# A change to a kernel

A Trainium2 kernel in raw Bass. Each change is traced through the code before it is run; then its result is given, and at the end why.

## The inputs

From the reference program:

~~~python
D_MODEL = 1024
BATCH = 1
SEQ = 256
DEPTH = 2
F32 = jnp.float32
RMS_EPS = 1e-6
NEG = -1e30
N_ATTN_HEADS = 8
ATTN_HEAD_DIM = 64
ATTN_WIDTH = N_ATTN_HEADS * ATTN_HEAD_DIM
REL_BUCKETS = 32
REL_MAX_DIST = 1024
SSD_HEADS = 24
SSD_HEAD_DIM = 64
SSD_INNER = SSD_HEADS * SSD_HEAD_DIM
SSD_GROUPS = 4
SSD_STATE = 128
SSD_CONV = 4
SSD_CHUNK = 128
SSD_XBC = SSD_INNER + 2 * SSD_GROUPS * SSD_STATE
SWA_KV_HEADS = 2
SWA_WINDOW = 128
SWA_BLOCK = 128
GDN_HEADS = 12
GDN_HEAD_DIM = 128
GDN_INNER = GDN_HEADS * GDN_HEAD_DIM
GDN_CONV = 4
GDN_CHUNK = 64
MOBA_BLOCK = 256
MOBA_TOPK = 3
MOBA_QBLOCK = 128
FFN_DIM = 2816
FFN_CONV = 3
MIX_WIDTH = SSD_INNER + ATTN_WIDTH
AB_SIZES = (SSD_INNER, SSD_XBC, SSD_HEADS, ATTN_WIDTH, SWA_KV_HEADS * ATTN_HEAD_DIM, SWA_KV_HEADS * ATTN_HEAD_DIM)
AB_COLS = sum(AB_SIZES)
AB_SPLITS = tuple(int(v) for v in np.cumsum(AB_SIZES)[:-1])
CD_COLS = sum(CD_SIZES)
CD_SPLITS = tuple(int(v) for v in np.cumsum(CD_SIZES)[:-1])
~~~

## The kernel

This version passes the check below. Parts that the changes do not touch are left out, as marked.

~~~python
from contextlib import ExitStack
import numpy as np
import concourse.bass as bass
from concourse import mybir
F32 = mybir.dt.float32
F32R = mybir.dt.float32r
ACT = mybir.ActivationFunctionType
ALU = mybir.AluOpType
AX = mybir.AxisListType
ds = bass.ds
P = 128
D_MODEL, SEQ = 1024, 256
DT = D_MODEL // P
NB = SEQ // P
AH, AD = 8, 64
SSD_H, SSD_P, SSD_G = 24, 64, 4
HPG = SSD_H // SSD_G
GH, GD, GC = 12, 128, 64
# ... lines 19 to 48 left out
for _name, _n in (("ident", 128), ("ident_wrap", 64), ("ones", 128), ("triu", 128), ("triu_chunk", 128), ("same_chunk", 128),
                  ("reverse", 128), ("keep", 128), ("keep_chunk", 64), ("level", LEVELS * 64),
# ... lines 51 to 53 left out
def constants():
# ... lines 55 to 60 left out
    put("triu", p <= f)
# ... lines 62 to 64 left out
    put("keep", np.where(f >= p, -NEG, NEG))
# ... lines 66 to 86 left out
def build(nc, w_dram, ada_dram, x_dram, prm_dram, row_dram, cst_dram, bucket_dram, rel_dram, scratch, out_dram):
    with ExitStack() as ctx:
        sem = lambda name: ctx.enter_context(nc.semaphore(name))
# ... lines 90 to 101 left out
        KB = 1024
        x = sb("x", [P, NB, D_MODEL])
# ... lines 104 to 134 left out
        y_junk = sb("y_junk", [P, NB, 2, 512], at=arena)
        x_junk = sb("x_junk", [P, NB, D_MODEL], at=arena)
        yr = sb("yr", [P, DT, SEQ], at=arena)
        yn = sb("yn", [P, NB, 2, 512], at=arena + 8 * KB)
        diag = sb("diag", [P, NB, P], at=arena + 22 * KB)
# ... lines 140 to 153 left out
        att_v = sb("att_v", [P, NB, 512], at=at_lo + 8 * KB)
        biases = (sb("bias0", [P, AH, SEQ], at=arena + 48 * KB), sb("bias1", [P, AH, SEQ], at=at_hi + 14 * KB))
        hankels = (sb("hankel0", [P, AH, SEQ], at=arena + 20 * KB), sb("hankel1", [P, AH, SEQ], at=at_hi))
        xs_tok = sb("xs_tok", [P, NB, 1536], at=arena + 20 * KB)
        b_tok = sb("b_tok", [P, SSD_G, P], at=arena + 32 * KB)
        cb = sb("cb", [P, NB, SSD_G, P], at=arena + 48 * KB)
        h_in = sb("h_in", [P, 1536], at=arena + 52 * KB)
        xd = sb("xd", [P, 1536], at=arena + 58 * KB)
        lmat = sb("lmat", [P, 2, 4, P], at=arena + 64 * KB)
        mmat = sb("mmat", [P, 2, 4, P], at=arena + 68 * KB)
# ... lines 164 to 169 left out
        NS = NB * GH
        v_tok = sb("v_tok", [P, NB, GH, GD], at=arena + 48 * KB)
        k_tok = sb("k_tok", [P, NB, GH, GD], at=arena + 36 * KB)
# ... lines 173 to 185 left out
        o_tok = sb("o_tok", [P, NB, GH, GD], at=extra)
        o_sq = sb("o_sq", [P, 3, 4, GD], at=at_hi + 8 * KB)
        o_t = sb("o_t", [P, 3, 4, P], at=arena)
        PB = [ctx.enter_context(nc.psum_tensor(f"proj{i}", [P, 512], F32)) for i in range(4)]
        AB = [ctx.enter_context(nc.psum_tensor(f"acc{i}", [P, 512], F32)) for i in range(4)]
        BANKS = PB + AB
        ada_ps = AB[3]
        def C(name, a=0, n=None, p0=0, p1=P):
            n = n or 128
            return cst[p0:p1, CST[name] + a:CST[name] + a + n]
        EPS = cst[:, CST["eps"]:CST["eps"] + 1]
        acc = lambda k: AB[k // 2][:, (k % 2) * SEQ:(k % 2 + 1) * SEQ]
        y_bank = lambda a, b: AB[2 * b + a]
        tile_at = lambda k: 18 + k if k < 4 else k - 4
        in_landed = [sem(f"in_landed{i}") for i in range(5)]
        bias_vec_stored, hankel_landed, out_stored = sem("bias_vec_stored"), sem("hankel_landed"), sem("out_stored")
        w_landed = [sem(f"w_landed{i}") for i in range(4)]
        ada_landed = [sem(f"ada_landed{i}") for i in range(8)]
        w_rounded, w_split, w_used = sem("w_rounded"), sem("w_split"), sem("w_used")
        ada_rows_mm, ada_copied = sem("ada_rows_mm"), sem("ada_copied")
        ada_terms, ada_added, mods_read = sem("ada_terms"), sem("ada_added"), sem("mods_read")
        act_step, dve_step = sem("act_step"), sem("dve_step")
        rel_ones, prm_turned, prm_ready, c_ready = (sem(n) for n in ("rel_ones", "prm_turned", "prm_ready", "c_ready"))
        vec_mm, vec_copied, hankel_mm, bias_ready = (sem(n) for n in ("vec_mm", "vec_copied", "hankel_mm", "bias_ready"))
        gain_made, g_spread, g_copied = (sem(n) for n in ("gain_made", "g_spread", "g_copied"))
        y_first, y_sqd, y_part, y_root, y_scaled, x_ready = (
            sem(n) for n in ("y_first", "y_sqd", "y_part", "y_root", "y_scaled", "x_ready"))
        x_sq, x_part, x_root, x_diag, x_turned, h_plain, h_scaled, h_rounded, h_ready = (
            sem(n) for n in ("x_sq", "x_part", "x_root", "x_diag", "x_turned", "h_plain", "h_scaled", "h_rounded", "h_ready"))
        z_silu = sem("z_silu")
        dt_read, conv_first, conv_taps, conv_done = (sem(n) for n in ("dt_read", "conv_first", "conv_taps", "conv_done"))
        copied = sem("copied")
        dt_copied, dt_turned, v0_copied, v0_turned = (sem(n) for n in ("dt_copied", "dt_turned", "v0_copied", "v0_turned"))
        up_first, up_taps, gelu_done, prod_done, g_rounded, g_ready = (
            sem(n) for n in ("up_first", "up_taps", "gelu_done", "prod_done", "g_rounded", "g_ready"))
        s_scored, s_biased, s_max, s_exp, s_norm = (sem(n) for n in ("s_scored", "s_biased", "s_max", "s_exp", "s_norm"))
        s_turned, s_copied, s_out, s_rounded, s_ready = (
            sem(n) for n in ("s_turned", "s_copied", "s_out", "s_rounded", "s_ready"))
# ... lines 224 to 231 stand in the diff
            sem(n) for n in ("q_sqd", "q_summed", "q_read", "k_sqd", "k_root", "k_scaled"))
        v_turned, v_copied, k_turned, k_copied = (sem(n) for n in ("v_turned", "v_copied", "k_turned", "k_copied"))
        g_cum_mm, g_cum, g_tail, g_tot = (sem(n) for n in ("gdn_cum_mm", "gdn_cum", "gdn_tail", "gdn_total"))
        g_decay_mm, g_diff, g_decay, g_gram_mm, g_gram = (
            sem(n) for n in ("gdn_decay_mm", "gdn_diff", "gdn_decay", "gdn_gram_mm", "gdn_gram"))
        i_off, i_y_mm, i_y, i_z_mm, i_zt_mm, i_inv = (
            sem(n) for n in ("inv_off", "inv_y_mm", "inv_y", "inv_z_mm", "inv_zt_mm", "inv_done"))
        g_scaled = sem("gdn_scaled")
        c_ks_mm, c_resid, c_tr_mm, c_vnew, c_o_mm, c_o, c_u_mm, c_state = (
            sem(n) for n in ("scan_ks_mm", "scan_resid", "scan_tr_mm", "scan_vnew", "scan_o_mm", "scan_o", "scan_u_mm", "scan_state"))
        o_ms = sem("o_ms")
        zeroed, resid_zeroed = sem("zeroed"), sem("resid_zeroed")
        o_sqd, o_root, o_scaled, o_turned, o_mixed, o_rounded = (
            sem(n) for n in ("o_sqd", "o_root", "o_scaled", "o_turned", "o_mixed", "o_rounded"))
        o_split = sem("o_split")
        freed = {}
        totals = {}
        for name, (n0, cnt) in PARTS.items():
            key = {"dt": (dt_read, 1), "conv": (conv_taps, 3), "up": (up_taps, 2)}.get(name[:-1], (copied, 1))
            if name[:-1] in ("out", "down"):
                continue
            for n in range(n0, n0 + cnt):
                at = totals.get(name[:-1] if key[1] > 1 else str(key[0]), 0) + key[1]
                totals[name[:-1] if key[1] > 1 else str(key[0])] = at
                freed[n] = (key[0], at, key[1])
        def bank_id(n):
            name = next(q for q, (n0, cnt) in PARTS.items() if n0 <= n < n0 + cnt)
# ... lines 259 to 262 left out
        before = {n: max((m for m in freed if m < n and bank_id(m) == bank_id(n)), default=None) for n in freed}
# ... lines 264 to 284 left out
        quad_rows = lambda i: (PB[2 - i % 2] if i < 4 else PB[3] if i > 6 else PB[2] if i == 5 else AB[3])[:, P * (i % 2 + 1):P * (i % 2 + 2)]
# ... lines 286 to 288 left out
        def S(name, a=0, n=48, p0=0, p1=P):
            names.setdefault(name, len(names))
            assert len(names) <= 34
            return small[p0:p1, names[name], a:a + n]
        NORM_AT = {"y_ms": 0, "y_part": 4, "y_rms": 6, "y_inv": 8, "x_ms": 10, "x_rms": 12, "x_inv": 14, "root_table": 16, "x_part": 17}
        M = lambda name, a, n: S("norm", NORM_AT[name] + a, n)
        def bc(ap, *shape):
            return ap.broadcast_to(list(shape))
        def one(ap):
            return ap.rearrange("p (a t) -> p a t", a=1)
        last_copy = {q: freed[PARTS[q][0] + PARTS[q][1] - 1][1] for q in ("k0", "v0", "z0", "k1", "v1", "z1")}
        O_BANK = (AB[3], PB[2])
        Y_BANK = (AB[2], AB[3], PB[2])
        POSTS = ("out0", "down0", "out1", "down1")
        G_BANKS = ((PB[0], PB[1]), (PB[1], PB[3]), (PB[0], PB[3]), (PB[1], PB[3]))
        G_ROWS = (g_low, g_low, g_high, g_low)
        ADA_BANK = {"down0": PB[0], "q1": PB[3], "k1": PB[3],
                    "v1": PB[3], "out1": PB[1], "down1": PB[2]}
# ... lines 307 to 318 left out
        V_BANK = (PB[0], PB[1])
        OUT_STEPS = [(g, b) for g in range(GH // 4) for b in range(NB)]
        GRAM_BANK = (AB[0], AB[1], AB[3], PB[3], PB[0], PB[3])
        SCAN_O = (PB[1], AB[0], AB[1])
# ... lines 323 to 434 left out
        def _(pe):
            def mm(out, a, b, start=True, stop=True):
                return pe.matmul(out, a, b, start=start, stop=stop, skip_group_check=True)
            def ada_quad(i):
# ... lines 439 to 442 left out
                for k in range(8):
                    for j in range(4):
                        last = mm(quad_rows(i)[32 * j:32 * j + 32, :], bc(c_cols[:, k:k + 1], P, 32), ada_slots(4 * i + j)[0][:, 0, k],
                                  k == 0, k == 7)
                last.then_inc(ada_rows_mm, 1)
            def ada_turn(i):
                pe.wait_ge(ada_copied, i + 1)
                mm(PB[3][:, 4 * i:4 * i + 4], ada_rows[:, i % 2], cst[:, CST["ident"]:CST["ident"] + P:32]).then_inc(ada_added, 4)
            def ada_sums(m, bank):
                p = ada_group(m)
                pe.wait_ge(ada_terms, 8 * p + 8)
                for q in range(len(ADA_GROUPS[p])):
                    last = mm(bank[:, m + q:m + q + 1], ada_buffer(p)[:, q], C("ones", 0, 1))
# ... lines 456 to 478 left out
            def turn_dt(layer):
                bank = banks[PARTS[f"dt{layer}"][0]]
                pe.wait_ge(dt_copied, layer + 1)
                for b in range(NB):
                    last = mm(bank[:, SEQ + 24 * b:SEQ + 24 * b + 24], dt_rows[:, b * P:b * P + P], C("ident", 0, 24))
# ... lines 484 to 509 left out
            def project_values(some):
                n0, cnt = PARTS["v1"]
                for k in some:
# ... lines 513 to 516 left out
                    for a in range(2):
# ... lines 518 to 520 left out
                        for p_, (u, v) in enumerate(((hi, h_hi), (hi, h_lo), (lo, h_hi))):
                            for b in range(NB):
# ... lines 523 to 526 left out
            def accumulate(post, some):
                name = POSTS[post]
                n0, cnt = PARTS[name]
                for k in some:
# ... lines 531 to 535 left out
                    for a in range(2):
                        pe.wait_ge(w_split, 2 * n + a + 1)
                        hi, lo = (w.rearrange("p a b -> p (a b)") for w in w_half(n, a)[:2])
                        for b in range(NB):
# ... lines 540 to 549 left out
            def spread_gain(post):
                layer, which = post // 2, 2 * (post % 2) + 1
                pe.wait_ge(gain_made, 4 * layer + which + 1)
                for k in range(DT):
                    last = mm(G_BANKS[post][k // 4][:, (k % 4) * P:(k % 4) * P + P], bc(gain[:, layer, which, k:k + 1], P, P), C("ident"))
# ... lines 555 to 562 left out
            def column_sums(out, tile, col, start, stop):
                for b in range(NB):
# ... lines 565 to 582 left out
            def attention(layer):
# ... lines 584 to 589 left out
                for h in range(AH):
# ... lines 591 to 595 left out
                    mm(AB[h % 3][:, SEQ:SEQ + P], q_[:, 0:P], k_[:, 0:P]).then_inc(s_scored, 1)
# ... lines 597 to 651 left out
            def ssd_outputs(n):
                b, h0 = n // 6, 4 * (n % 6)
                pe.wait_ge(d_mmat, n + 1)
                if n >= 3:
                    pe.wait_ge(d_y, n - 2)
# ... lines 657 to 663 left out
                last.then_inc(d_y_mm, 1)
            def ssd():
# ... lines 666 to 687 left out
                mm(PB[2][:, 48:72], C("ones"), S("da", 0, 24)).then_inc(d_cum_mm, 1)
# ... lines 689 to 693 left out
                pe.wait_ge(d_cum, 1)
                pe.wait_ge(d_item, 13)
                def decay_rows(n):
                    b, h0 = n // 6, 4 * (n % 6)
                    if n >= 2:
                        pe.wait_ge(d_decay, n - 1)
# ... lines 700 to 702 left out
                    last.then_inc(d_decay_mm, 1)
# ... lines 704 to 716 left out
                pe.wait_ge(d_y, 12)
# ... lines 718 to 795 left out
            def gdn():
# ... lines 797 to 873 left out
                for n, (g, b) in enumerate(OUT_STEPS):
# ... lines 875 to 879 left out
                    for q in range(4):
                        last = mm(PB[1 + n % 3][:, q * P:q * P + P], o_tok[:, b, 4 * g + q], C("ident", GC, P))
# ... lines 882 to 885 left out
            for g in range(PRM_G):
                last = pe.transpose(PB[g // 4][:, (g % 4) * P:(g % 4 + 1) * P], prm_rows[:, g, :], C("ident"))
# ... lines 888 to 898 left out
            for v in range(2):
                last = mm(PB[2 * v][0:AH, 0:384], rel[0:33, :], bucket[0:33, v, :])
# ... lines 901 to 962 left out
        def _(act):
            chain = [0]
            def link(ins):
                chain[0] += 1
                ins.then_inc(act_step, 1)
                act.wait_ge(act_step, chain[0])
# ... lines 969 to 1009 left out
            def conv(layer):
                dst, base = convs[layer], layer * XBC_T
                cnt = (XBC_T, GQ_T)[layer]
                def first(k, i, j, ps):
                    w = prm[:, ds(PRM[f"conv{layer}_w"] + 3 * cnt + k, 1)]
                    b = prm[:, ds(PRM["conv0_b"] + k, 1)] if layer == 0 else 0.0
                    act.activation(dst[:, ds(k, 1), :], one(ps), ACT.Identity, bias=b, scale=w).then_inc(conv_first, 1)
# ... lines 1017 to 1021 left out
            def up(layer):
                base = 2 * FT * layer
                def first(k, i, j, ps):
# ... lines 1025 to 1028 left out
                    act.activation((yv if half else yg)[:, s], ps, ACT.Identity, bias=b, scale=w).then_inc(up_first, 1)
# ... lines 1030 to 1047 left out
            def post_norm(post):
                end = 2 * sum(PARTS[POSTS[post]])
                def square(a, b):
                    act.activation(y_junk[:, b, a], y_bank(a, b)[:, :], ACT.Square, scale=D_MODEL ** -0.5,
                                   accum_out=M("y_ms", 2 * a + b, 1)).then_inc(y_sqd, 1)
                def root(b):
                    act.wait_ge(y_sqd, 4 * post + 3 + b)
                    act.wait_ge(y_part, post + 1)
                    act.activation(M("y_rms", b, 1), M("y_ms", 2 + b, 1), ACT.Sqrt, bias=M("y_part", b, 1)).then_inc(y_root, 1)
# ... lines 1057 to 1066 left out
            def mean_squares(norm):
                for b in range(NB):
# ... lines 1069 to 1073 left out
                    act.activation(x_junk[:, b, 0:w], x[:, b, 0:w], ACT.Square, scale=D_MODEL ** -0.5, accum_out=M("x_ms", b, 1)).then_inc(x_sq, 1)
# ... lines 1075 to 1077 left out
                    act.activation(M("x_rms", b, 1), M("x_ms", b, 1), ACT.Sqrt, bias=M("x_part", 0, 1) if w == 512 else EPS).then_inc(x_root, 1)
            def pre_norm(norm, first_unit):
# ... lines 1080 to 1088 left out
                for k in range(DT):
# ... lines 1090 to 1092 left out
                    if m % 2 == 0:
                        act.activation(h_hi[:, k], acc(k), ACT.Identity, bias=shift, scale=g).then_inc(h_rounded, 1)
                        act.activation(yr[:, k], acc(k), ACT.Identity, bias=shift, scale=g).then_inc(h_plain, 1)
# ... lines 1096 to 1101 left out
            def attention(layer):
                n8 = AH * layer
                act.wait_ge(s_max, layer + 1)
                for h in range(AH):
                    if layer and h == 4:
                        stream("v1", some=(3,))
                        act.wait_ge(w_used, 2 * (PARTS["v1"][0] + 4))
                        for b in range(NB):
                            act.activation(att_v[:, b], V_BANK[b][:, :], ACT.Copy).then_inc(copied, 2)
                        act.wait_ge(s_max, 3)
                    act.activation(scores[:, h, 0:SEQ], scores[:, h, 0:SEQ], ACT.Exp, bias=S("neg_max", h, 1),
                                   accum_out=S("prob_sum", h, 1)).then_inc(s_exp, 1)
                    act.activation(scores[:, h, SEQ:384], scores[:, h, SEQ:384], ACT.Exp, bias=S("neg_max", 8 + h, 1),
# ... lines 1115 to 1119 left out
                if layer == 0:
                    act.activation(S("sink_exp", 0, 16), S("sink_exp", 0, 16), ACT.Exp).then_inc(s_exp, 1)
# ... lines 1122 to 1127 left out
                for h in range(AH):
# ... lines 1129 to 1131 left out
                    act.activation(probs_t[:, h % 4], AB[h % 3][:, 0:384], ACT.Copy).then_inc(s_copied, 1)
# ... lines 1133 to 1144 left out
            def gates(layer):
# ... lines 1146 to 1148 left out
                act.activation(S("e", 0, n), S("abs", 0, n), ACT.Exp, scale=-1.0).then_inc(gate_exp, 1)
                act.activation(S("a", 0, heads), rows[:, ROW[f"a_log{layer}"]:ROW[f"a_log{layer}"] + heads], ACT.Exp).then_inc(gate_exp, 1)
                act.activation(S("be", 0, 24), S("bx", 0, 24), ACT.Exp, scale=-1.0).then_inc(gate_exp, 1)
                act.wait_ge(gate_ln, layer + 1)
                act.activation(S("ln", 0, n), S("u", 0, n), ACT.Ln).then_inc(gate_exp, 1)
            def copy_z(k, i, j, ps):
                act.activation(zs[:, k], ps, ACT.Copy).then_inc(copied, 1)
            def z_to_silu(k, i, j, ps):
                act.activation(zs1[:, k], ps, ACT.Silu).then_inc(copied, 1)
            def silu_z():
                act.wait_ge(copied, last_copy["z0"])
                for g in range(4):
                    act.activation(zs[:, 3 * g:3 * g + 3], zs[:, 3 * g:3 * g + 3], ACT.Silu).then_inc(z_silu, 1)
            def ssd():
                flat = lambda ap: ap.rearrange("p a b -> p (a b)")
                def item(m, dst, width=512):
                    act.wait_ge(d_item_mm, m + 1)
                    act.activation(dst, AB[m % 4][:, 0:width], ACT.Copy).then_inc(d_item, 1)
                gates(0)
                for m in range(6):
                    item(m, xs_tok[:, m // 3, 512 * (m % 3):512 * (m % 3) + 512])
                item(6, flat(b_tok[:, :, :]))
                ada_copy(8)
                for b in range(NB):
                    item(7 + b, flat(cb[:, b]))
                act.wait_ge(d_cum, 1)
                act.activation(S("tail", 0, 24), S("tail", 0, 24), ACT.Exp).then_inc(d_tail, 1)
                stream("z0", copy_z, some=(4,))
# ... lines 1177 to 1187 stand in the diff
                        ada_copy(9 + n // 2)
                silu_z()
                for g in range(SSD_G):
                    act.wait_ge(d_gated, g + 1)
                    act.activation(y_sq[:, g], y_ssd[:, 3 * g:3 * g + 3], ACT.Square).then_inc(d_sq, 1)
                    if g == 1:
                        stream("out0", some=(0,))
                stream("out0", some=(1,))
                act.wait_ge(d_sum, SSD_G)
                act.activation(group_rms[:, :], PB[2][:, 0:256], ACT.Sqrt, bias=EPS, scale=1.0 / 384).then_inc(d_root, 1)
                for g in range(SSD_G):
                    stream("out0", some=(2 + g,))
                    act.wait_ge(d_mix, g + 1)
                    act.activation(a_hi[:, 3 * g:3 * g + 3], y_mix[:, 3 * g:3 * g + 3], ACT.Copy).then_inc(d_rounded, 1)
            def square(n):
                if n >= 3:
                    act.wait_ge(q_summed, n - 2)
                act.activation(q_sq[:, n % 3], conv1[:, 2 * n:2 * n + 2], ACT.Square).then_inc(q_sqd, 1)
            def key_squares(n):
                act.wait_ge(k_turned, n + 1)
                if n:
                    act.wait_ge(k_sqd, 4 * n)
                for q in range(4):
                    act.activation(k_junk[:, q], AB[n % 4][:, q * P:q * P + P], ACT.Square,
                                   accum_out=S("k_sum", 4 * n + q, 1)).then_inc(k_sqd, 1)
            def key_root():
                act.wait_ge(k_sqd, 24)
                act.activation(S("k_len", 0, 24), S("k_sum", 0, 24), ACT.Sqrt, bias=EPS).then_inc(k_root, 1)
            def tails():
                act.wait_ge(g_cum, 1)
                act.activation(S("tail", 0, 24), S("tail", 0, 24), ACT.Exp).then_inc(g_tail, 1)
                for j in range(2):
                    act.activation(S(f"tot{j}", 0, 24), S(f"tot{j}", 0, 24), ACT.Exp).then_inc(g_tot, 1)
            def decays(n):
                flat = lambda ap: ap.rearrange("p a b -> p (a b)")
                act.wait_ge(g_diff, n + 1)
                act.activation(flat(egc[:, 4 * n:4 * n + 4]), AB[n % 4][:, :], ACT.Exp)
                d_ = flat(dec[:, 4 * n:4 * n + 4])
                act.activation(d_, d_, ACT.Exp).then_inc(g_decay, 1)
            def gdn():
                flat = lambda ap: ap.rearrange("p a b -> p (a b)")
                for lv in range(1, LEVELS):
                    for m in range(3):
                        s8 = slice(8 * m, 8 * m + 8)
                        act.wait_ge(i_y_mm, 3 * lv + m + 1)
                        act.activation(flat(step_y[:, s8]), BANKS[m][:, :], ACT.Copy).then_inc(i_y, 1)
# ... lines 1234 to 1260 left out
            def turned_values():
                act.wait_ge(v0_turned, 1)
                act.activation(att_v[:, :, 0:P], banks[PARTS["v0"][0]][:, SEQ:2 * SEQ].rearrange("p (b c) -> p b c", b=NB),
                               ACT.Copy).then_inc(copied, 1)
            def mixer(layer):
                stream(f"dt{layer}", lambda k, i, j, ps: act.activation(dt_rows[:, :], ps, ACT.Copy).then_inc(dt_copied, 1))
                conv(layer)
                for q in range(4):
# ... lines 1269 to 1272 left out
                    last = act.activation(biases[layer][:, 2 * q:2 * q + 2].rearrange("p a b -> p (a b)"), AB[q][:, :], ACT.Copy)
                last.then_inc(bias_ready, 1)
                query = lambda k, i, j, ps: act.activation(att_q[:, j], ps, ACT.Copy, scale=AD ** -0.5).then_inc(copied, 1)
# ... lines 1276 to 1335 left out
        def _(dve):
            chain = [0]
            def link(ins):
                chain[0] += 1
                ins.then_inc(dve_step, 1)
                dve.wait_ge(dve_step, chain[0])
            def fl(ap):
                return ap.rearrange("p a b -> p (a b)")
            def split_half(n, a, i=0):
# ... lines 1345 to 1348 left out
                dve.tensor_tensor(lo, src, hi.bitcast(F32), ALU.subtract).then_inc(w_split, 1)
            def ada_term(m, k, i=0):
# ... lines 1351 to 1353 left out
                if k == 0:
# ... lines 1355 to 1358 left out
                    dve.tensor_scalar(dst, w, c_, None, ALU.mult).then_inc(ada_terms, 1)
                else:
                    dve.wait_ge(ada_terms, 8 * p + k + 8 * i)
                    dve.scalar_tensor_tensor(dst, w, c_, dst, ALU.mult, ALU.add).then_inc(ada_terms, 1)
            def stream(name, work=None, after=None, some=None):
                n0, cnt = PARTS[name]
                def step(k, i, j):
# ... lines 1366 to 1389 left out
                    if name == "down1" and isinstance(k, int) and k == 3:
                        read_mods(92, 96, PB[2])
# ... lines 1392 to 1401 left out
            def taps(dst, w, ps, width, done, base, between):
                for s in range(1, width):
# ... lines 1404 to 1407 left out
                    dve.scalar_tensor_tensor(dst(slice(s, SEQ)), ps(slice(0, SEQ - s)), w(width - 1 - s), dst(slice(s, SEQ)),
                                             ALU.mult, ALU.add).then_inc(done, 1)
            def read_dt(layer):
# ... lines 1411 to 1413 left out
                v = banks[PARTS[f"dt{layer}"][0]][:, SEQ:SEQ + 48].rearrange("p (b c) -> p b c", b=NB)
                two = lambda t: S(t, 0, 2 * heads).rearrange("p (a b) -> p a b", a=2)
                r0 = ROW[f"dt_bias{layer}"]
                b_ = bc(rows[:, r0:r0 + heads].rearrange("p (a b) -> p a b", a=1), P, 2, heads)
                if layer:
                    link(dve.tensor_copy(two("bx"), v[:, :, 0:heads]))
                dve.tensor_tensor(two("dtx"), v[:, :, layer * heads:(layer + 1) * heads], b_, ALU.add).then_inc(dt_read, 1)
            def conv(layer):
                dst, base, cnt = convs[layer], layer * XBC_T, (XBC_T, GQ_T)[layer]
                def work(k, i, j, ps, halves):
                    dve.wait_ge(conv_first, base + k + 1)
                    taps(lambda t: dst[:, ds(k, 1), t], lambda tap: prm[:, ds(PRM[f"conv{layer}_w"] + tap * cnt + k, 1)],
                         lambda t: one(ps[:, t]), 4, conv_taps, 3 * (base + k), halves)
# ... lines 1427 to 1429 left out
            def up(layer):
                base = 2 * FT * layer
                def work(k, i, j, ps, halves):
# ... lines 1433 to 1438 left out
                    if half:
# ... lines 1440 to 1442 left out
                        dve.tensor_tensor(prod[:, s], yg[:, s], y, ALU.mult).then_inc(prod_done, 1)
                def after(k, i, j):
                    if j % 2:
                        pair = 2 * i + j // 2
                        dve.wait_ge(g_rounded, FT * layer + pair + 1)
                        dve.tensor_tensor(a_lo[:, ds(pair, 1), :], prod[:, j // 2 % 2:j // 2 % 2 + 1],
                                          a_hi[:, ds(pair, 1), :].bitcast(F32), ALU.subtract).then_inc(g_ready, 1)
                stream(f"up{layer}", work, after)
            def read_mods(a, b, bank):
                dve.wait_ge(ada_added, b)
                m = mods[:, :, :, :].rearrange("p l s k -> p (l s k)")
                dve.tensor_tensor(m[:, a:b], bank[:, a:b], prm[:, PRM["ada_b"] + a:PRM["ada_b"] + b], ALU.add).then_inc(mods_read, 1)
            def make_gain(layer, which, mods_at):
# ... lines 1456 to 1460 left out
                if which % 2 == 0:
                    link(dve.scalar_tensor_tensor(g, m, 1.0, w, ALU.add, ALU.mult))
                else:
                    link(dve.tensor_tensor(g, m, w, ALU.mult))
                dve.sem_inc(gain_made, 1)
            def late_gains(name):
                if name == "down0":
                    read_mods(52, 72, PB[0])
                    make_gain(1, 0, 3)
                    make_gain(1, 1, 3)
                elif name == "out1":
                    read_mods(80, 92, PB[1])
                    make_gain(1, 2, 5)
            def post_norm(post):
                end = 2 * sum(PARTS[POSTS[post]])
                def scaled(a, b):
                    dve.tensor_tensor(yn[:, b, a], y_bank(a, b)[:, :], G_ROWS[post][:, a], ALU.mult).then_inc(y_scaled, 1)
                def add(b):
                    dve.wait_ge(y_root, 2 * post + b + 1)
                    link(dve.reciprocal(M("y_inv", b, 1), M("y_rms", b, 1)))
                    dve.wait_ge(y_scaled, 4 * post + 4)
                    for c in (slice(0, D_MODEL),) if b == 0 else (slice(0, 512), slice(512, D_MODEL)):
                        dve.scalar_tensor_tensor(x[:, b, c], yn[:, b].rearrange("p a c -> p (a c)")[:, c], M("y_inv", b, 1), x[:, b, c],
                                                 ALU.mult, ALU.add).then_inc(x_ready, 1)
# ... lines 1485 to 1490 left out
                dve.tensor_scalar(M("y_part", 0, 2), M("y_ms", 0, 2), EPS_COL, None, ALU.add).then_inc(y_part, 1)
# ... lines 1492 to 1495 left out
                add(0)
                add(1)
                if post < 3:
                    unit_x(post + 1, 0)
                    dve.wait_ge(x_ready, 3 * post + 3)
                    dve.tensor_tensor_reduce(x_junk[:, 1, 512:D_MODEL], x[:, 1, 512:D_MODEL], x[:, 1, 512:D_MODEL], 1.0 / D_MODEL, EPS_COL,
                                             ALU.mult, ALU.add, M("x_part", 0, 1)).then_inc(x_part, 1)
            def unit_x(norm, b):
                dve.wait_ge(x_root, 2 * norm + b + 1)
                link(dve.reciprocal(M("x_inv", b, 1), M("x_rms", b, 1)))
                dve.tensor_scalar(diag[:, b], C("ident"), M("x_inv", b, 1), None, ALU.mult).then_inc(x_diag, 1)
            def pre_norm(norm, first_unit):
# ... lines 1508 to 1512 left out
                def plain(k):
                    dve.wait_ge(x_turned, 4 * norm + k // 2 + 1)
                    dve.tensor_scalar(yr[:, k], acc(k), gain[:, layer, 2 * which, k:k + 1], mods[:, layer, 3 * which, k:k + 1],
                                      ALU.mult, ALU.add).then_inc(h_scaled, 1)
                def rest(k):
# ... lines 1518 to 1522 left out
                    dve.tensor_tensor(h_lo[:, k], yr[:, k], h_hi[:, k].bitcast(F32), ALU.subtract).then_inc(h_ready, 1)
# ... lines 1524 to 1528 left out
            def attention(layer):
# ... lines 1530 to 1532 left out
                for h in range(AH):
                    dve.wait_ge(s_scored, n8 + h + 1)
                    dve.tensor_tensor_reduce(scores[:, h, 0:SEQ], AB[h % 3][:, 0:SEQ], biases[layer][:, h], 1.0, -3e38, ALU.add, ALU.max,
                                             S("max", h, 1)).then_inc(s_biased, 1)
                    dve.tensor_tensor_reduce(scores[:, h, SEQ:384], AB[h % 3][:, SEQ:384], biases[layer][:, h, P:SEQ], 1.0, -3e38, ALU.add, ALU.max,
                                             S("max", 8 + h, 1)).then_inc(s_biased, 1)
                    if layer and h % 4 == 3:
                        dve.wait_ge(s_biased, 2 * (n8 + h + 1))
                        dve.tensor_scalar(heads(S("neg_max", 0, 16), h // 4), heads(S("max", 0, 16), h // 4), -1.0, None, ALU.mult).then_inc(s_max, 1)
                dve.wait_ge(s_biased, 2 * (n8 + AH))
                sink = bc(rows[:, ROW["sinks"]:ROW["sinks"] + 8].rearrange("p (a b) -> p a b", a=1), P, 2, 8)
                two = lambda t: S(t, 0, 16).rearrange("p (a b) -> p a b", a=2)
                if layer == 0:
                    link(dve.tensor_tensor(two("max"), two("max"), sink, ALU.max))
                    dve.tensor_tensor(two("sink_exp"), sink, two("max"), ALU.subtract)
                if layer == 0:
                    dve.tensor_scalar(S("neg_max", 0, 16), S("max", 0, 16), -1.0, None, ALU.mult).then_inc(s_max, 1)
# ... lines 1550 to 1554 left out
                if layer == 0:
                    link(dve.tensor_tensor(S("prob_sum", 0, 16), S("prob_sum", 0, 16), S("sink_exp", 0, 16), ALU.add))
                if layer == 0:
                    link(dve.reciprocal(S("inv_sum", 0, 16), S("prob_sum", 0, 16)))
                for h in range(AH):
# ... lines 1560 to 1562 left out
                    if layer and h % 4 == 0:
                        link(dve.reciprocal(heads(S("inv_sum", 0, 16), h // 4), heads(S("prob_sum", 0, 16), h // 4)))
                    dve.tensor_scalar(scores[:, h, 0:SEQ], scores[:, h, 0:SEQ], S("inv_sum", h, 1), None, ALU.mult)
                    dve.tensor_scalar(scores[:, h, SEQ:384], scores[:, h, SEQ:384], S("inv_sum", 8 + h, 1), None, ALU.mult).then_inc(s_norm, 1)
# ... lines 1567 to 1570 left out
                for t in range(4):
# ... lines 1572 to 1574 left out
                    dve.tensor_tensor(a_lo[:, 18 + t], O_BANK[t % 2][:, 0:SEQ], a_hi[:, 18 + t].bitcast(F32), ALU.subtract).then_inc(s_ready, 1)
                    if layer == 0 and t == 1:
                        stream("z0", some=(3,))
            def gates(layer):
                n, heads = (48, SSD_H) if layer == 0 else (24, GH)
                link(dve.scalar_tensor_tensor(S("abs", 0, n), S("dtx", 0, n), -1.0, S("dtx", 0, n), ALU.mult, ALU.max))
                if layer == 0:
                    link(dve.memset(S("bx", 0, 24), 0.0))
                dve.tensor_scalar(S("relu", 0, n), S("dtx", 0, n), 0.0, None, ALU.max).then_inc(gate_abs, 1)
                dve.wait_ge(gate_exp, 4 * layer + 3)
                link(dve.tensor_scalar(S("u", 0, n), S("e", 0, n), 1.0, None, ALU.add))
                link(dve.tensor_scalar(S("um", 0, n), S("u", 0, n), -1.0, None, ALU.add))
                dve.tensor_scalar(S("be1", 0, 24), S("be", 0, 24), 1.0, None, ALU.add).then_inc(gate_ln, 1)
                link(dve.tensor_tensor(S("um", 0, n), S("e", 0, n), S("um", 0, n), ALU.subtract))
                link(dve.reciprocal(S("ur", 0, n), S("u", 0, n)))
                dve.wait_ge(gate_ln, layer + 1)
                link(dve.reciprocal(S("beta", 0, 24), S("be1", 0, 24)))
                link(dve.tensor_tensor(S("um", 0, n), S("um", 0, n), S("ur", 0, n), ALU.mult))
                link(dve.tensor_tensor(S("um", 0, n), S("um", 0, n), S("relu", 0, n), ALU.add))
                dve.wait_ge(gate_exp, 4 * layer + 4)
                link(dve.tensor_tensor(S("dt", 0, n), S("um", 0, n), S("ln", 0, n), ALU.add))
                two = lambda t: S(t, 0, n).rearrange("p (a b) -> p a b", a=2)
                a_ = bc(S("a", 0, heads).rearrange("p (a b) -> p a b", a=1), P, 2, heads)
                dve.scalar_tensor_tensor(two("da"), two("dt"), -1.0, a_, ALU.mult, ALU.mult).then_inc(gate_ready, 1)
            def ssd():
                gates(0)
                dve.wait_ge(in_landed[3], 16)
                for half in range(2):
                    r = slice(half * 64, half * 64 + 64)
                    link(dve.tensor_copy(S("d", 0, 12, half * 64, half * 64 + 64), rows[r, ROW["d"] + half:ROW["d"] + 24:2]))
                for b in range(NB):
                    heads = xs_tok[:, b].rearrange("p (h d) -> p h d", h=24)
                    dve.wait_ge(d_item, 3 * b + 3)
# ... lines 1608 to 1630 stand in the diff
                    if n >= 2:
                        dve.wait_ge(d_y_mm, n - 1)
                    for g in range(h0 // HPG, (h0 + 3) // HPG + 1):
                        q = slice(max(HPG * g - h0, 0), min(HPG * g + HPG - h0, 4))
# ... lines 1635 to 1641 stand in the diff
                    dve.wait_ge(d_y_mm, n + 1)
                    for q in range(2):
                        c = slice(b * P, b * P + P)
                        last = dve.scalar_tensor_tensor(y_ssd[:, t0 + q, c], conv0[:, t0 + q, c], S("d", t0 + q, 1),
                                                        Y_BANK[n % 3][:, q * P:q * P + P], ALU.mult, ALU.add)
                    last.then_inc(d_y, 1)
                def gate(g):
                    t = slice(3 * g, 3 * g + 3)
# ... lines 1650 to 1661 stand in the diff
                gate(0)
                gate(1)
                gate(2)
                outputs(11)
                gate(3)
                stream("out0", some=(0,))
                dve.wait_ge(d_root, 1)
                dve.reciprocal(group_inv[:, :], group_rms[:, :]).then_inc(d_inv, 1)
                stream("out0", some=(1,))
                for g in range(SSD_G):
                    dve.wait_ge(d_spread, g // 2 + 1)
                    for k in range(3 * g, 3 * g + 3):
                        last = dve.scalar_tensor_tensor(y_mix[:, k], y_ssd[:, k], prm[:, PRM["ssd_norm"] + k:PRM["ssd_norm"] + k + 1],
                                                        PB[g // 2][:, (g % 2) * SEQ:(g % 2 + 1) * SEQ], ALU.mult, ALU.mult)
                    last.then_inc(d_mix, 1)
                    stream("out0", some=(2 + g,))
                    mix_rest(g)
            def mix_rest(g):
                dve.wait_ge(d_rounded, g + 1)
                for k in range(3 * g, 3 * g + 3):
                    dve.tensor_tensor(a_lo[:, k], y_mix[:, k], a_hi[:, k].bitcast(F32), ALU.subtract).then_inc(mix_ready, 1)
            stack = lambda ap, n: bc(ap.rearrange("p (s d) -> p s d", d=1), ap.shape[0], ap.shape[1], n)
            three = lambda bank: bank[:, :].rearrange("p (a d) -> p a d", a=8)
            def decay_sums():
                dve.wait_ge(g_cum_mm, 1)
                link(dve.tensor_copy(S("cum", 0, 24), PB[2][:, 0:24]))
                for j in range(2):
                    dve.tensor_copy(S(f"tot{j}", 0, 24), PB[2][:, 48 + 24 * j:72 + 24 * j])
                dve.tensor_tensor(S("tail", 0, 24), PB[2][:, 24:48], S("cum", 0, 24), ALU.subtract).then_inc(g_cum, 1)
            def keys(n):
# ... lines 1692 to 1694 left out
                dve.tensor_tensor(k_tok[:, b, h:h + 4], AB[n % 4][:, :].rearrange("p (a d) -> p a d", a=4),
                                  stack(S("tail", 4 * n, 4), GD), ALU.mult).then_inc(k_copied, 1)
            def scaled_beta():
                dve.wait_ge(k_sqd, 24)
                link(dve.tensor_scalar(S("k_inv", 0, 24), S("k_sum", 0, 24), EPS_COL, None, ALU.add))
                link(dve.reciprocal(S("k_inv", 0, 24), S("k_inv", 0, 24)))
                link(dve.tensor_tensor(S("beta", 0, 24), S("beta", 0, 24), S("k_inv", 0, 24), ALU.mult))
            def value_tiles(n):
# ... lines 1703 to 1705 left out
                dve.tensor_tensor(v_tok[:, b, h:h + 4], AB[(n + 2) % 4][:, :].rearrange("p (a d) -> p a d", a=4),
                                  stack(S("k_len", 4 * n, 4), GD), ALU.mult).then_inc(v_copied, 1)
            def decays(n):
                keep = bc(C("keep_chunk", 0, GC).rearrange("p (a d) -> p a d", a=1), P, 4, GC)
                dve.wait_ge(g_decay_mm, n + 1)
                ps = AB[n % 4][:, :].rearrange("p (a d) -> p a d", a=4)
                for j in range(2):
                    r = slice(j * GC, j * GC + GC)
                    last = dve.tensor_tensor(dec[r, 4 * n:4 * n + 4], ps[r, :, r], stack(S("cum", 4 * n, 4, r.start, r.stop), GC), ALU.subtract)
                link(last)
                dve.tensor_tensor(dec[:, 4 * n:4 * n + 4], dec[:, 4 * n:4 * n + 4], keep, ALU.min).then_inc(g_diff, 1)
            def query_lengths():
                dve.wait_ge(q_summed, 6)
                dve.tensor_scalar(S("o_eps", 0, 24), PB[3][:, 96:120], EPS_COL, EPS_COL * GD, ALU.add, ALU.mult).then_inc(q_read, 1)
            def off_blocks(lv, m):
                s8 = slice(8 * m, 8 * m + 8)
                mask = bc(C("level", lv * GC, GC).rearrange("p (a d) -> p a d", a=1), P, 8, GC)
                dve.tensor_tensor(off[:, s8], sys_t[:, s8], mask, ALU.mult).then_inc(i_off, 1)
            def systems(m):
                ident = bc(C("ident_chunk", 0, GC).rearrange("p (a d) -> p a d", a=1), P, 8, GC)
# ... lines 1726 to 1728 left out
                link(dve.tensor_tensor(sys_t[:, s8], three(GRAM_BANK[2 * m]), dec[:, s8], ALU.mult))
                link(dve.tensor_tensor(sys_t[:, s8], sys_t[:, s8], stack(S("beta", 8 * m, 8), GC), ALU.mult))
                dve.sem_inc(g_gram, 1)
                dve.wait_ge(g_gram_mm, 2 * m + 2)
                dve.tensor_tensor(attn_t[:, s8], three(GRAM_BANK[2 * m + 1]), dec[:, s8], ALU.mult).then_inc(g_gram, 1)
                off_blocks(0, m)
                dve.wait_ge(i_off, m + 1)
                dve.tensor_tensor(inv_t[:, s8], ident, off[:, s8], ALU.subtract)
            def gdn():
                ident = bc(C("ident_chunk", 0, GC).rearrange("p (a d) -> p a d", a=1), P, 8, GC)
                def scale_chunks(first, b):
                    t = conv1[:, first:first + GH, b * P:b * P + P]
                    dve.tensor_tensor(t, t, egc[:, b * GH:b * GH + GH], ALU.mult).then_inc(g_scaled, 1)
                for lv in range(LEVELS):
                    if lv == 0:
                        for m in range(3):
                            s8 = slice(8 * m, 8 * m + 8)
                            dve.wait_ge(i_y_mm, m + 1)
                            dve.tensor_tensor(inv[:, s8], ident, three(BANKS[m]), ALU.subtract).then_inc(i_inv, 1)
# ... lines 1748 to 1751 left out
                    if lv:
                        for m in range(3):
                            s8 = slice(8 * m, 8 * m + 8)
                            dve.wait_ge(i_inv, 3 * (lv - 1) + m + 1)
                            if lv < LEVELS - 1:
                                dve.wait_ge(i_z_mm, 3 * (lv - 1) + m + 1)
                                dve.tensor_tensor(inv[:, s8], inv[:, s8], three(BANKS[3 + m]), ALU.subtract)
                            dve.wait_ge(i_zt_mm, 3 * (lv - 1) + m + 1)
                            dve.tensor_tensor(inv_t[:, s8], inv_t[:, s8], three(BANKS[m]), ALU.subtract).then_inc(i_inv, 1)
# ... lines 1761 to 1764 left out
                def residual(n):
# ... lines 1766 to 1771 left out
                    else:
                        dve.wait_ge(c_ks_mm, n - 2)
                        dve.tensor_tensor(resid[r, c % 2, n % 2], v_tok[r, b, 4 * g:4 * g + 4],
                                          BANKS[0][r, :].rearrange("p (a d) -> p a d", a=4), ALU.subtract).then_inc(c_resid, 1)
                def values(n):
# ... lines 1777 to 1779 left out
                    dve.tensor_tensor(v_new[r, c % 2, g], BANKS[2 + n % 2][r, :].rearrange("p (a d) -> p a d", a=4),
                                      stack(S("beta", b * GH + 4 * g, 4, r.start, r.stop), GD), ALU.mult).then_inc(c_vnew, 1)
                def states(n):
# ... lines 1783 to 1790 left out
                    for q in range(4):
                        h = 4 * g + q
                        last = dve.scalar_tensor_tensor(state[:, h], state[:, h], S(f"tot{j}", b * GH + h, 1),
                                                        BANKS[6 + n % 2][:, q * GD:q * GD + GD], ALU.mult, ALU.add)
# ... lines 1795 to 1804 left out
                def o_rest(n):
# ... lines 1806 to 1808 left out
                    dve.tensor_tensor(a_lo[:, 4 * g:4 * g + 4, t], o_t[:, n % 3], a_hi[:, 4 * g:4 * g + 4, t].bitcast(F32),
                                      ALU.subtract).then_inc(o_split, 1)
# ... lines 1811 to 1813 left out
                def scale(n):
                    g, b = OUT_STEPS[n]
                    o = o_tok[:, b, 4 * g:4 * g + 4]
                    dve.tensor_tensor(o, o, stack(S("o_inv", b * GH + 4 * g, 4), GD), ALU.mult).then_inc(o_scaled, 1)
                dve.wait_ge(o_sqd, 48)
                dve.scalar_tensor_tensor(S("o_rms", 0, 24), S("o_rms", 0, 24), 1.0 / GD, S("o_eps", 0, 24), ALU.mult, ALU.add).then_inc(o_ms, 1)
                dve.wait_ge(o_root, 1)
                link(dve.reciprocal(S("o_inv", 0, 24), S("o_rms", 0, 24)))
                dve.wait_ge(c_o, 12)
                dve.wait_ge(copied, last_copy["z1"])
                scale(0)
                scale(1)
                stream("out1", some=(0,))
                for n, (g, b) in enumerate(OUT_STEPS):
                    if n + 2 < len(OUT_STEPS):
                        scale(n + 2)
# ... lines 1830 to 1834 left out
                    dve.scalar_tensor_tensor(o_t[:, n % 3], PB[1 + n % 3][:, :].rearrange("p (a t) -> p a t", a=4),
                                             prm[:, PRM["gdn_norm"]:PRM["gdn_norm"] + 1],
                                             zs1[:, 4 * g:4 * g + 4, b * P:b * P + P], ALU.mult, ALU.mult).then_inc(o_mixed, 1)
# ... lines 1838 to 1840 left out
            def mixer(layer):
# ... lines 1842 to 1846 left out
                if layer:
# ... lines 1848 to 1870 left out
                    read_mods(72, 80, PB[3])
# ... lines 1872 to 1874 left out
                if layer == 0:
# ... lines 1876 to 1878 left out
                    read_mods(16, 52, PB[3])
# ... lines 1880 to 1887 left out
            dve.tensor_copy(prm[:, 0:512], PB[0][:, :])
            dve.tensor_copy(prm[:, 512:PRM_G * P], PB[1][:, 0:PRM_G * P - 512]).then_inc(prm_ready, 1)
# ... lines 1890 to 1893 left out
            for v in range(2):
                last = dve.tensor_copy(bias_vec[0:AH, v], PB[2 * v][0:AH, 0:384])
            last.then_inc(vec_copied, 1)
            read_mods(0, 16, PB[3])
# ... lines 1898 to 1933 left out
def kernel(**inputs):
# ... lines 1935 to 1958 left out
    arrays = {
        "w_stream": w_stream, "ada_stream": ada_stream,
        "x_tiles": np.ascontiguousarray(v["x"][0].reshape(NB, P, D_MODEL).transpose(1, 0, 2)),
# ... lines 1962 to 1967 left out
    out = nc.dram_tensor("out_tiles", (P, NB, D_MODEL), F32, kind="ExternalOutput").ap()
# ... lines 1969 to 1972 left out
~~~

## The check

Each version is built for the chip and then run in the instruction-level simulator with its race detector on. The run must end, and the outputs must be finite and agree with the reference within bounds. A version can fail by a data race, a semaphore race, a deadlock, NaN or inf, wrong values, a read of memory that it has not written, or a refusal by the build. The simulator fills memory that was never written with NaN and refuses most reads of bytes that still belong to an earlier tile. The race detector takes semaphore waits and drains, with what follows from them, as order. Queue order serves between TensorE's matmuls and transposes, except in the row-tile case below; on another engine it does not order a compute instruction's write after an earlier compute instruction's read, whatever the distance. It also counts as data races, when nothing orders them, two engines on one PSUM bank and 32-partition quadrant, reads included; two matmuls from different row tiles of one tiling mode into one bank and quadrant; and two Pool instructions in which different Q7 cores both read or both write the same 16 partitions, the cores being counted from each operand's start partition. A wait on an engine's compute instruction covers its earlier compute instructions. Most reads of SBUF or PSUM bytes last written under another tensor's name are refused, padding included.

## Change 1, to the kernel above

~~~diff
--- before.py
+++ after.py
@@ -224,8 +224,8 @@
         gate_abs, gate_exp, gate_ln, gate_ready = (sem(n) for n in ("gate_abs", "gate_exp", "gate_ln", "gate_ready"))
         d_item_mm, d_item, d_cum_mm, d_cum, d_tail, d_xd = (sem(n) for n in ("ssd_item_mm", "ssd_item", "ssd_cum_mm", "ssd_cum", "ssd_tail", "ssd_xd"))
         d_stepped = sem("ssd_stepped")
-        d_decay_mm, d_diff, d_decay, d_mmat, d_y_mm, d_y = (
-            sem(n) for n in ("ssd_decay_mm", "ssd_diff", "ssd_decay", "ssd_mmat", "ssd_y_mm", "ssd_y"))
+        d_decay_mm, d_masked, d_decay, d_mmat, d_y_mm, d_y = (
+            sem(n) for n in ("ssd_decay_mm", "ssd_masked", "ssd_decay", "ssd_mmat", "ssd_y_mm", "ssd_y"))
         d_gated, d_sq, d_sum, d_root, d_inv, d_spread, d_mix, d_rounded, mix_ready = (
             sem(n) for n in ("ssd_gated", "ssd_sq", "ssd_sum", "ssd_root", "ssd_inv", "ssd_spread", "ssd_mix", "ssd_rounded", "mix_ready"))
         q_sqd, q_summed, q_read, k_sqd, k_root, k_scaled = (
@@ -1177,11 +1177,16 @@
                 for g in range(SSD_G):
                     item(9 + g, h_in[:, 384 * g:384 * g + 384], 384)
                 for n in range(12):
-                    act.wait_ge(d_diff, n + 1)
+                    act.wait_ge(d_decay_mm, n + 1)
                     if n >= 6:
                         act.wait_ge(d_y_mm, n - 1)
                         act.activation(flat(cexp[:, n % 2]), AB[n % 2][:, :], ACT.Exp)
-                    act.activation(flat(lmat[:, n % 2]), flat(lmat[:, n % 2]), ACT.Exp).then_inc(d_decay, 1)
+                    if n >= 2:
+                        act.wait_ge(d_mmat, n - 1)
+                    for q in range(4):
+                        last = act.activation(lmat[:, n % 2, q], AB[n % 2][:, q * P:q * P + P], ACT.Exp,
+                                              bias=S("minus_cum", 24 * (n // 6) + 4 * (n % 6) + q, 1))
+                    last.then_inc(d_decay, 1)
                     if n < 7:
                         stream("z0", copy_z, some=(5 + n,))
                     if n % 2 and n < 8:
@@ -1608,23 +1613,14 @@
                     dve.tensor_tensor(heads, heads, bc(S("dt", 24 * b, 24).rearrange("p (h d) -> p h d", d=1), P, 24, 64),
                                       ALU.mult).then_inc(d_stepped, 1)
                 dve.wait_ge(d_cum_mm, 1)
-                link(dve.tensor_copy(S("cum", 0, 48), PB[2][:, 0:48]))
-                dve.tensor_tensor(S("tail", 0, 24), PB[2][:, 48:72], S("cum", 0, 24), ALU.subtract).then_inc(d_cum, 1)
+                link(dve.tensor_scalar(S("minus_cum", 0, 48), PB[2][:, 0:48], -1.0, None, ALU.mult))
+                dve.tensor_tensor(S("tail", 0, 24), PB[2][:, 48:72], S("minus_cum", 0, 24), ALU.add).then_inc(d_cum, 1)
                 dve.wait_ge(d_tail, 1)
                 dve.wait_ge(d_stepped, 1)
                 dve.tensor_tensor(xd[:, :].rearrange("p (h d) -> p h d", h=24), xs_tok[:, 0].rearrange("p (h d) -> p h d", h=24),
                                   bc(S("tail", 0, 24).rearrange("p (h d) -> p h d", d=1), P, 24, 64), ALU.mult).then_inc(d_xd, 1)
                 dve.wait_ge(d_item, 9)
                 stream("z0", some=(4,))
-                def diff(n):
-                    b, h0 = n // 6, 4 * (n % 6)
-                    dve.wait_ge(d_decay_mm, n + 1)
-                    if n >= 2:
-                        dve.wait_ge(d_mmat, n - 1)
-                    for q in range(4):
-                        last = dve.scalar_tensor_tensor(lmat[:, n % 2, q], AB[n % 2][:, q * P:q * P + P], S("cum", 24 * b + h0 + q, 1),
-                                                        C("keep"), ALU.subtract, ALU.min)
-                    last.then_inc(d_diff, 1)
                 def weights(n):
                     b, h0 = n // 6, 4 * (n % 6)
                     dve.wait_ge(d_decay, n + 1)
@@ -1635,7 +1631,7 @@
                         one = (P, q.stop - q.start, P)
                         if b:
                             dve.tensor_tensor(cexp[:, n % 2, q], cexp[:, n % 2, q], bc(conv0[:, 16 + g:17 + g, P:2 * P], *one), ALU.mult)
-                        last = dve.tensor_tensor(mmat[:, n % 2, q], lmat[:, n % 2, q], bc(cb[:, b, g:g + 1], *one), ALU.mult)
+                        last = dve.scalar_tensor_tensor(mmat[:, n % 2, q], lmat[:, n % 2, q], 1.0, bc(cb[:, b, g:g + 1], *one), ALU.min, ALU.mult)
                     last.then_inc(d_mmat, 1)
                 def outputs(n):
                     b, t0 = n // 6, 2 * (n % 6)
@@ -1650,12 +1646,13 @@
                     dve.wait_ge(z_silu, g + 1)
                     dve.wait_ge(d_y, (8, 9, 11, 12)[g])
                     dve.tensor_tensor(y_ssd[:, t], y_ssd[:, t], zs[:, t], ALU.mult).then_inc(d_gated, 1)
-                diff(0)
+                for b in range(NB):
+                    dve.tensor_tensor(cb[:, b], cb[:, b], bc(one(C("triu")), P, SSD_G, P), ALU.mult).then_inc(d_masked, 1)
                 for n in range(12):
                     if n < 7:
                         stream("z0", some=(5 + n,))
-                    if n < 11:
-                        diff(n + 1)
+                    if n in (0, 6):
+                        dve.wait_ge(d_masked, n // 6 + 1)
                     weights(n)
                     if n:
                         outputs(n - 1)
~~~

### Trace

1. Hunks in the diff's order.
 - Semaphore `ssd_diff` becomes `ssd_masked`.
 - ACT loop over 12 steps: waits on `d_decay_mm` and `d_mmat`, then four Exps from `AB[n % 2]` into `lmat[:, n % 2, q]`, with bias `S("minus_cum", ...)`.
 - DVE: `cum` is replaced by `minus_cum`, `tail` is formed by an add, and `diff` is removed.
 - DVE `weights`: product becomes min with 1.0, then mult.
 - DVE: two in-place products of `cb[:, b]` with `triu` before the loop, and waits on `d_masked` at n = 0 and 6.

2. Semaphore. Uses printed: the two increments on the masks and waits for 1 and 2, all on DVE. b = 0 is issued before b = 1, and DVE is FIFO. At n = 0 the target is 0 // 6 + 1 = 1, at n = 6 it is 2. `d_diff` had one waiter, the ACT loop, and one producer, `diff`; both go. PE's printed `decay_rows` waits on `d_decay`, not on `d_diff`.

3. Sign and value. Before: `lmat = exp(min(AB - cum, keep))`. Now the Exp takes `AB + minus_cum`; the Trainium skill's ScalarE page gives func(scale * in + bias), with a [128,1] bias read per partition. `minus_cum` is -1 times `PB[2][:, 0:48]`. Index: old `24 * b + h0 + q` with h0 = 4 * (n % 6); new `24 * (n // 6) + 4 * (n % 6) + q`. n = 0: 0..3; n = 7: 28..31; n = 11: 44..47. Equal, inside 48. `tail` is total plus minus_cum, as before.

4. Does losing `keep` change values? `keep` is NEG where f < p, so those entries became exp(-1e30) = 0. Now `triu` is 1 for p <= f and 0 below, the exact complement, and it zeroes `cb`. Where f >= p, da is -dt * a with positive dt and a, so the exponent is at most about 0 and min with 1.0 leaves it apart from rounding. Where f < p the exponent is positive and may grow past fp32's Exp range.

5. Is inf * 0 then a NaN? The order in `scalar_tensor_tensor(mmat, lmat, 1.0, cb, ALU.min, ALU.mult)` is min first: min(inf, 1) = 1, and 1 * 0 = 0. The product stays finite. An inf may stand in `lmat` itself, depending on input sizes that are not printed. `lmat` is read by this instruction only in the printed lines, and the check states its finiteness demand for outputs. This remains a small residual risk.

6. Who writes `minus_cum` before ACT reads it? `link(dve.tensor_scalar(S("minus_cum", 0, 48), ...))` precedes the `d_cum` increment, and ACT does `act.wait_ge(d_cum, 1)` before its tail Exp, so all 48 columns are ordered. GDN's `cum` is written afresh in `decay_sums` on 0..24, and its printed readers take 0..24 for `tail` or 4n..4n+4 with n up to 5, at most 24. No printed reader keeps the SSD's old `cum`.

7. Does one more name break `assert len(names) <= 34`? Printed names: neg_max, prob_sum, sink_exp, max, inv_sum, norm, da, tail, abs, e, a, be, bx, ln, u, um, be1, ur, beta, relu, dt, dtx, d, cum, k_sum, k_len, tot0, tot1, k_inv, o_eps, o_rms, o_inv: 32. With minus_cum, 33. Omitted lines could hold others, which cannot be settled; the printed count fits.

8. `lmat` slots. ACT at n writes slot n % 2, last read by `weights(n-2)`, whose increment makes `d_mmat` n - 1. n = 2 waits for 1, n = 11 for 10. n = 0 and 1 are first uses. Earlier owners of arena + 64 KB: PE waits `d_cum` 1 and `d_item` 13 before `decay_rows(0)`, and ACT waits `d_decay_mm` 1, so ACT inherits DVE's work through `d_cum`, its own up to item 12, and PE's earlier matmuls. DVE's printed work after `d_cum` and before the loop is `xd` (58 to 64 KB), the z0 split and the masks, none of them in 64 to 68 KB. Ordered.

9. PSUM. `decay_rows(n)` rewrites `AB[n % 2]` after `d_decay` n - 1, whose increment sits on ACT's fourth Exp of step n - 2. That covers the cexp Exp and the four lmat Exps, now the only readers. DVE no longer touches these banks; its outputs read AB[2], AB[3] and PB[2]. No second engine meets ACT on AB[0] or AB[1]. Later reuse follows `d_mmat` 12, which follows `d_decay` 12.

10. `cexp`. At n >= 6 ACT waits `d_y_mm` n - 1, so outputs(n-2) has read the slot; DVE's in-place multiply came before `d_mmat` n - 1, on which that matmul waited. `weights(n)` waits `d_decay` n + 1, which covers ACT's write. The removed d_diff wait protected only lmat and the AB read order, both covered in steps 8 and 9.

11. `cb` masks. ACT writes `cb` by items 7 and 8; DVE has `dve.wait_ge(d_item, 9)` before them, so both halves have landed. Each mask reads and writes the same elements in place. The reader `weights` is on the same engine, where the skill says the DVE drain does not make a read-after-write safe, but the `d_masked` waits at n = 0 and n = 6 come before the first read of each half. Printed PE lines do not read `cb`.

12. Python and shapes. `one = (P, ...)` is local to `weights`; in `ssd` itself `one` is the outer function. `one(C("triu"))` is [128, 1, 128], broadcast to [128, 4, 128], matching `cb[:, b]`. All operands start at partition 0, so the quadrant hang does not apply. min/mult operands have the old product's shapes. ACT reads 128 fp32 columns of one bank and writes SBUF: legal.

13. Deadlock? ACT at n formerly waited on diff(n), which waited `d_decay_mm` n + 1 and `d_mmat` n - 1. Now ACT waits on exactly those two. DVE loses waits and gains only waits on its own earlier masks. n = 2: `d_mmat` 1 needs weights(0), which needs `d_decay` 1, ACT's step 0. n = 11 needs weights(9), ACT's step 9. `stream("z0", ...)` keeps its place in both queues relative to weights. No new cycle.

14. Weighing. The riskiest new access is ACT's write of `lmat` on a reused slot, closed by `act.wait_ge(d_mmat, n - 1)`; next the overflow below the diagonal, closed by `ALU.min` before `ALU.mult` together with the masked `cb`. What remains is an inf held in `lmat`, and unseen names against 34. The forecast is a pass.

Verdict before the run: it passes the check (chance of passing: 84 in 100).

### Result

The version produced NaN or inf.

~~~text
NonfiniteError: dt.float32@acc0_set+256:[[512, 128], [1, 128]]_acted has 2475 nonfinite elements, 15.106201171875%
~~~

## Trying a fix

Steps 4 and 5 found it. `acc0` is AB[0], and +256 with 128 columns is q = 2 of an even n; 2475 nonfinite elements stop the run at ACT's Exp, before `ALU.min`. The exponent needs its bound on ACT: Relu of the negated difference, then Exp with scale -1.

~~~diff
--- before.py
+++ after.py
@@ -1185,7 +1185,8 @@
                         act.wait_ge(d_mmat, n - 1)
                     for q in range(4):
-                        last = act.activation(lmat[:, n % 2, q], AB[n % 2][:, q * P:q * P + P], ACT.Exp,
-                                              bias=S("minus_cum", 24 * (n // 6) + 4 * (n % 6) + q, 1))
-                    last.then_inc(d_decay, 1)
+                        last = act.activation(lmat[:, n % 2, q], AB[n % 2][:, q * P:q * P + P], ACT.Relu,
+                                              bias=S("cum", 24 * (n // 6) + 4 * (n % 6) + q, 1), scale=-1.0)
+                    link(last)
+                    act.activation(flat(lmat[:, n % 2]), flat(lmat[:, n % 2]), ACT.Exp, scale=-1.0).then_inc(d_decay, 1)
                     if n < 7:
                         stream("z0", copy_z, some=(5 + n,))
@@ -1614,6 +1615,6 @@
                                       ALU.mult).then_inc(d_stepped, 1)
                 dve.wait_ge(d_cum_mm, 1)
-                link(dve.tensor_scalar(S("minus_cum", 0, 48), PB[2][:, 0:48], -1.0, None, ALU.mult))
-                dve.tensor_tensor(S("tail", 0, 24), PB[2][:, 48:72], S("minus_cum", 0, 24), ALU.add).then_inc(d_cum, 1)
+                link(dve.tensor_copy(S("cum", 0, 48), PB[2][:, 0:48]))
+                dve.tensor_tensor(S("tail", 0, 24), PB[2][:, 48:72], S("cum", 0, 24), ALU.subtract).then_inc(d_cum, 1)
                 dve.wait_ge(d_tail, 1)
                 dve.wait_ge(d_stepped, 1)
~~~

Relu(cum - AB) is never negative, so the second Exp stays between 0 and 1; kept entries have their old value, and `triu` in `cb` clears the rest. `link` orders the Exp after all four Relus, and `d_decay` still covers every bank read. GDN rewrites `cum` only after DVE has waited for `d_decay` 12. The new risks are the extra `act_step` counts and a second fault behind the overflow; both look small. Chance of passing: 88 in 100.

The patched version passed the check.

The run confirms that bounding the argument before the Exp removes the nonfinite values and that the added `act_step` counts do no harm; the patched version was not run on a chip. The patch cures the fault. It gives up the `minus_cum` bias and adds an ACT pass over `lmat`, while `diff` stays gone from DVE. "needs its bound on ACT" is too narrow: the old clamp stood on DVE. `ALU.min` with 1.0 is now needless.

## Why change 1 failed

The check decides it: a version fails by "NaN or inf", and the message names the result of an activation, not an output. Before the change, `ALU.subtract, ALU.min` with `C("keep")` held the masked elements at -1e30 ahead of the Exp; the change moved the limit behind it. On a chip, min precedes mult and the masked `cb` gives 0, so the result is likely right; not run.

The trace in hindsight. Step 5 went wrong. It wrote "An inf may stand in `lmat` itself" and passed over it with "the check states its finiteness demand for outputs". The check also lists "NaN or inf" among the failures without limiting it to outputs, and the run shows that an inf in an Exp's result is enough to fail, whatever `ALU.min` does afterwards. Step 14 then counted this as a remainder and named `ALU.min` before `ALU.mult` as the closing line, although that line runs after the inf exists.

Step 4 had the fact, "may grow past fp32's Exp range", and left the size open. The printed code shows sums over 128 rows and a removed `keep` that limited the exponent, which made overflow the first thing to test.

Step 10 says outputs(n-2) where the wait on `d_y_mm` covers PE's `ssd_outputs(n-2)`; the order it claims holds.

To carry over. When a mask or clamp is moved from before an Exp to after it, bound the Exp's argument over the masked elements too, or show that it cannot overflow: under a check that rejects inf on the way, a later min or multiplication by zero comes too late.
